# A change to a kernel

A Trainium2 kernel in Tile. Each change is traced through the code before it is run; then its result is given, and at the end why.

## The inputs

From the reference program:

~~~python
D_MODEL = 1024
BATCH = 1
SEQ = 256
DEPTH = 2
CTX_LEN = 256
GRID_W = 64
EPS = 1e-6
N_BRANCH = 4
BRANCH_W = 512
Q_BLOCK = 128
ROPE_BASE = 10000.0
MLA_HEADS = 8
MLA_NOPE = 64
MLA_ROPE = 32
MLA_V = 64
MLA_Q_RANK = 256
MLA_KV_RANK = 128
NA_HEADS = 8
NA_HEAD_DIM = 64
NA_WIN_R = 8
NA_WIN_C = 16
HY_WIDTH = 512
HY_ORDER = 2
HY_SHORT = 3
HY_EMB = 33
HY_FFN = 64
HY_TARGET = 1e-2
HY_FAST_DECAY_PCT = 0.3
HY_SLOW_DECAY_PCT = 1.5
GLA_HEADS = 4
GLA_DK = 64
GLA_DV = 128
GLA_GATE_RANK = 16
GLA_TAU = 16.0
GLA_CHUNK = 64
IN_TOTAL = (MLA_Q_RANK + MLA_KV_RANK + MLA_ROPE + MLA_HEADS * MLA_V
            + 4 * NA_HEADS * NA_HEAD_DIM + (HY_ORDER + 2) * HY_WIDTH
            + 2 * GLA_HEADS * GLA_DK + 2 * GLA_HEADS * GLA_DV + 2 * GLA_GATE_RANK
            + N_BRANCH * D_MODEL)
Z_NAMES = ('mla_z', 'na_z', 'hy_z', 'gla_z')
kernel_name = 'hybrid_parallel_mla_na_hyena_gla'
~~~

The reference program's inputs, by name, type and shape:

~~~text
x: float32 [1, 256, 1024]
c: float32 [1, 1024]
ctx: float32 [1, 256, 1024]
c_ctx: float32 [1024]
ada_w: float32 [2, 1024, 3072]
ada_b: float32 [2, 3072]
pre_g: float32 [2, 1024]
post_g: float32 [2, 1024]
w_in: float32 [2, 1024, 10688]
mla_q_norm: float32 [2, 256]
mla_w_uq: float32 [2, 256, 768]
mla_kv_norm: float32 [2, 128]
mla_w_ukv: float32 [2, 128, 1024]
na_rpb: float32 [2, 8, 15, 31]
hy_conv_w: float32 [2, 3, 1536]
hy_conv_b: float32 [2, 1536]
hy_pe_w1: float32 [2, 33, 64]
hy_pe_b1: float32 [2, 64]
hy_pe_freq: float32 [2, 2, 64]
hy_pe_w2: float32 [2, 64, 64]
hy_pe_b2: float32 [2, 64]
hy_pe_w3: float32 [2, 64, 2048]
hy_skip: float32 [2, 2, 512]
gla_wg2: float32 [2, 2, 16, 256]
gla_bg: float32 [2, 2, 256]
gla_norm: float32 [2, 128]
w_branch: float32 [2, 4, 512, 1024]
w_out: float32 [2, 1024, 1024]
~~~

## The kernel

This version passes the check below. Parts that the changes do not touch are left out, as marked.

~~~python
import math
from contextlib import ExitStack
import numpy as np
import concourse.bass as bass
import concourse.tile as tile
from concourse import mybir
F32 = mybir.dt.float32
F32R = mybir.dt.float32r
U8 = mybir.dt.uint8
AF = mybir.ActivationFunctionType
ALU = mybir.AluOpType
AX = mybir.AxisListType
P = 128
D = 1024
KT = D // P
SEQ = 256
CTX = 256
NTOK = CTX + SEQ
DEPTH = 2
GRID_W = 64
EPS = 1e-6
CHUNK = 64
# ... lines 23 to 36 left out
    for name, at in (
        [(z, _start(z)) for z in Z_NAMES]
        + [(f"na_{c}", _start("na_qkv") + 512 * i) for i, c in enumerate("qkv")]
        + [(f"hy_{c}", _start("hy_proj") + 512 * i) for i, c in enumerate(("x1", "x2", "u"))]
        + [("gla_qk", _start("gla_qk")), ("gla_v", _start("gla_v"))]
        + [(f"merge{i}", _start("merge") + 512 * i) for i in range(8)]
# ... lines 43 to 47 left out
for _n, _c in CHUNKS.items():
    CH_OFF[_n] = _o
    _o += D * len(_c)
W_TOTAL = _o
BY_CHANNEL = Z_NAMES + ("na_q", "na_k", "hy_x1", "hy_x2", "hy_u", "gla_qk")
# ... lines 53 to 59 stand in the diff
def _constants():
    f32 = np.float32
    out = {}
    out["ident"] = np.eye(P, dtype=f32)
    k = np.arange(128)[None, :] + 0.5
    j = np.arange(128)[:, None]
# ... lines 66 to 77 left out
    win = np.exp(-t_norm[:, None] * deltas[None, :]).astype(f32)
# ... lines 79 to 85 left out
    sign = np.repeat(np.array([-1.0, 1.0, -1.0, 1.0]), 8)
    sin = np.concatenate([np.zeros((CTX, 32)), np.sin(a4) * sign]).astype(f32)
    krt = np.stack([cos, sin])
    out["kr_tab"] = np.ascontiguousarray(krt[:, CTX:].reshape(2, 2, P, 32).transpose(2, 1, 0, 3))
    sc = 96.0 ** -0.5
    ev = np.concatenate([np.ones((64, NTOK)), cos.T, sin.T]) * sc
# ... lines 92 to 100 stand in the diff
    return out
def _pieces(w, k, n):
    b, rows, cols = w.shape
    return w.reshape(b, rows // (k * P), k, P, cols // n, n).transpose(0, 4, 1, 3, 2, 5).reshape(b, -1)
def _layout(x, c, ctx, c_ctx, ada_w, ada_b, pre_g, post_g, w_in, mla_q_norm, mla_w_uq, mla_kv_norm, mla_w_ukv, na_rpb,
            hy_conv_w, hy_conv_b, hy_pe_w1, hy_pe_b1, hy_pe_freq, hy_pe_w2, hy_pe_b2, hy_pe_w3, hy_skip, gla_wg2, gla_bg,
            gla_norm, w_branch, w_out):
    L = DEPTH
    f32 = np.float32
# ... lines 110 to 117 stand in the diff
        wi.append(_pieces(w_in[:, :, cols], *((KT, P) if name in BY_CHANNEL else (4, len(cols) // 2))))
    d["w_in"] = np.concatenate(wi, axis=1)
    d["w_branch"] = _pieces(w_branch.reshape(L * 4, 512, D), 4, 256).reshape(L, 4, 4, -1)
    d["w_out"] = _pieces(w_out, 4, 256).reshape(L, 8, -1)
    par = np.zeros((L, P, NPAR), f32)
    def put(name, a):
# ... lines 124 to 129 stand in the diff
    put("conv_b", hy_conv_b.reshape(L, 12, P).transpose(0, 2, 1))
    put("bg", gla_bg.reshape(L, 4, P).transpose(0, 2, 1))
    put("gla_norm", gla_norm[:, :, None])
    put("b1", hy_pe_b1[:, :, None])
    put("f1", hy_pe_freq[:, 0, :, None])
    put("b2", np.concatenate([hy_pe_b2, hy_pe_b2], axis=1)[:, :, None])
# ... lines 136 to 159 left out
    for r in range(2):
        wg[:, 16 * r : 16 * r + 16, r] = gla_wg2[:, r].reshape(L, 16, 2, P)
    d["wg2"] = wg
    return {k: np.ascontiguousarray(v) for k, v in d.items()}
TWO_PI = 2.0 * math.pi
PI_C1 = 6.28125
PI_C2 = float(np.float32(TWO_PI - PI_C1))
# ... lines 167 to 173 stand in the diff
class Block:
    def __init__(self, ctx, tc, dram, out):
        self.tc, self.nc, self.d, self.out = tc, tc.nc, dram, out
        pool = lambda name, bufs, **kw: ctx.enter_context(tc.tile_pool(name=name, bufs=bufs, **kw))
        self.const = pool("const", 1)
# ... lines 179 to 196 stand in the diff
        self.ab = [self.small.tile([P, 2, 2, KT], F32, tag=f"ab{l}", name=f"ab{l}") for l in range(DEPTH)]
    def spawn(self, gen, prio):
        t = Task(gen, prio, self.clock)
        i = len(self.tasks)
        while i and self.tasks[i - 1].prio > prio:
            i -= 1
        self.tasks.insert(i, t)
        return t
    def drive(self):
        while self.tasks:
            go, soon = None, None
            for t in self.tasks:
# ... lines 209 to 212 left out
                if t.ready <= self.clock:
                    go = t
                    break
                soon = t.ready if soon is None else min(soon, t.ready)
            if go is None:
                assert soon is not None, "tasks wait for one another"
# ... lines 219 to 229 left out
    def name(self, base):
        self.n += 1
        return f"{base}_{self.n}"
    def S(self, base="s", shape=(P, 512)):
        return self.s.tile(list(shape), F32, tag="s", name=self.name(base))
    def T(self, base="t", shape=(P, 512)):
        return self.tp.tile(list(shape), F32, tag="t", name=self.name(base))
    def M(self, base):
        return self.mg.tile([P, 2, 512], F32, tag="mg", name=self.name(base))
# ... lines 239 to 243 left out
    def t(self, cols, base="tiny"):
        return self.tiny.tile([P, cols], F32, tag=f"t{cols}", name=self.name(base))
    def ps(self, pool, base, shape=(P, 512)):
        return pool.tile(list(shape), F32, tag="ps", name=self.name(base))
    def mul(self, eng, out, a, b):
        eng.tensor_tensor(out=out, in0=a, in1=b, op=ALU.mult)
    def add(self, eng, out, a, b):
        eng.tensor_tensor(out=out, in0=a, in1=b, op=ALU.add)
    def sub(self, eng, out, a, b):
        eng.tensor_tensor(out=out, in0=a, in1=b, op=ALU.subtract)
    def stt(self, out, a, s, b, op0, op1):
        self.nc.vector.scalar_tensor_tensor(out=out, in0=a, scalar=s, in1=b, op0=op0, op1=op1)
    def ts(self, out, a, s1, op0, s2=None, op1=None, eng=None):
        kw = {} if op1 is None else {"op1": op1}
        (eng or self.nc.vector).tensor_scalar(out=out, in0=a, scalar1=s1, scalar2=s2, op0=op0, **kw)
    def mm(self, out, lhsT, rhs, start=True, stop=True, skip=False, cost=None):
        self.nc.tensor.matmul(out, lhsT, rhs, start=start, stop=stop, skip_group_check=skip)
        if cost is None:
            cols = 1
            for w in rhs.shape[1:]:
                cols *= w
# ... lines 265 to 273 stand in the diff
    def rstd(self, ss, cols, scale=1.0):
        nc = self.nc
        m, r = self.t(cols, "ms"), self.t(cols, "rstd")
        nc.gpsimd.tensor_scalar(out=m, in0=ss, scalar1=scale, scalar2=EPS, op0=ALU.mult, op1=ALU.add)
        nc.gpsimd.tensor_tensor(out=r, in0=m, in1=self.mhalf[:, :cols], op=ALU.pow)
        return r
    def split(self, hi, lo, src, lo_eng=None):
        self.nc.scalar.copy(hi, src)
        self.sub(lo_eng or self.nc.vector, lo, src, hi.bitcast(F32))
    def piece(self, src, k, n, spare=False):
        nc = self.nc
        raw = self.raw.tile([P, 1024], F32, tag="raw", name=self.name("raw"))
        nc.sync.dma_start(raw[:, : k * n], src.rearrange("(p f) -> p f", p=P))
        if spare:
            parts = [[self.s.tile([P, 512], F32R, tag="s", name=self.name("w")) for _ in range(2)] for _ in range(2)]
        else:
            parts = [self.wp.tile([P, 1024], F32R, tag=tag, name=self.name(tag)) for tag in ("wh", "wl")]
            parts = [(t[:, : k * n // 2], t[:, k * n // 2 : k * n]) for t in parts]
        out = []
        for f in range(2):
            hi, lo = (p[f] for p in parts)
            sl = slice(f * k * n // 2, (f + 1) * k * n // 2)
            nc.scalar.copy(hi, raw[:, sl])
            self.sub(nc.vector, lo, raw[:, sl], hi.bitcast(F32))
            out += [[t[:, i * n : i * n + n] for t in (hi, lo)] for i in range(k // 2)]
        return out
# ... lines 300 to 302 left out
    def w_tok(self, l, name, c, n=256):
        return self.rows([self.w_in(l, name, 2 * c + i, 4, n) for i in range(2)])
    @staticmethod
    def rows(halves):
        return sum(halves, []).__getitem__
    def hT(self, s, kt, a, b):
        hi, lo = self.h[s]
        return hi[:, kt, a:b], lo[:, kt, a:b]
    def tok(self, w, lhs, nk, s, base):
        ps = self.ps(self.pmm, base, (P, 2, 256))
        for i in range(2):
            for kt in range(nk):
                self.mm3(ps[:, i, :], lhs(s, kt, i * P, i * P + P), w(kt), kt == 0, kt == nk - 1)
                if kt % 2:
                    yield 0
        return ps
    def proj_chan(self, l, name, ct, streams):
        w = self.w_in(l, name, ct, KT, P)
        ps = self.ps(self.pmm, "pc")
# ... lines 322 to 327 left out
    def setup(self):
        nc, d = self.nc, self.d
        C = self.const
        cc = C.tile([P, KT, 2], F32, tag="cc", name="cc")
        nc.scalar.dma_start(cc, d["cc"])
        self.par = []
        self.mhalf = C.tile([P, 4], F32, tag="mhalf", name="mhalf")
        nc.gpsimd.memset(self.mhalf, -0.5)
        self.ones = C.tile([P, P], F32, tag="ones", name="ones")
        nc.gpsimd.memset(self.ones, 1.0)
        self.sv = C.tile([P, KT, 32], F32, tag="sv", name="sv")
        nc.gpsimd.memset(self.sv, 0.0)
        th = C.tile([P, KT, 2], F32, tag="th", name="th")
        nc.scalar.activation(th, cc, AF.Tanh, scale=0.5)
        self.ts(th, th, 0.5, ALU.mult, 0.5, ALU.add)
        self.mul(nc.vector, self.sv[:, :, 0:2], th, cc)
# ... lines 344 to 350 stand in the diff
            p = C.tile([P, NPAR], F32, tag=f"par{l}", name=f"par{l}")
            nc.scalar.dma_start(p, d["par"][l])
            self.par.append(p)
        self.ident = C.tile([P, P], F32, tag="ident", name="ident")
        nc.scalar.dma_start(self.ident, d["ident"])
        self.dft = C.tile([P, 8, P], F32, tag="dft", name="dft")
    def setup_rest(self):
        nc, d = self.nc, self.d
        C = self.const
        self.kr_tab = C.tile([P, 2, 2, 32], F32, tag="kr_tab", name="kr_tab")
        nc.scalar.dma_start(self.kr_tab, d["kr_tab"])
        self.causal = C.tile([P, 2, P], U8, tag="causal", name="causal")
        c32 = self.T("c32", (P, 2, P))
# ... lines 364 to 427 stand in the diff
        for half in range(2):
            sl = slice(half * 512, half * 512 + 512)
            pg = self.T("pg")
            nc.gpsimd.dma_start(pg, d["post_g"][l : l + 1, sl].to_broadcast([P, 512]))
            for s in streams:
                g = self.S("gate")
# ... lines 434 to 437 left out
    def norm_in(self, l, s, xt, delay=4.0):
        nc = self.nc
        yield delay
        v = 1 - s
        ab = self.ab[l]
        xn = []
        for i in range(2):
            ss = self.t(1, "ss")
            a = [self.T("xn"), self.T("xn")]
            ss2 = self.t(2, "ss2")
            for j in range(2):
                nc.scalar.activation(a[j], xt[j][:, i, :], AF.Square, accum_out=ss2[:, j : j + 1])
            self.add(nc.vector, ss, ss2[:, 0:1], ss2[:, 1:2])
            r = self.rstd(ss, 1, 1.0 / D)
# ... lines 452 to 462 stand in the diff
                for i in range(2):
                    self.tr(ps[:, kk, i * P : i * P + P], xn[i][kt // 4][:, (kt % 4) * P : (kt % 4) * P + P])
            h32 = self.T("h32", (P, 2, 256))
            for kk in range(2):
                a, b = (ab[:, v, i, 2 * q + kk : 2 * q + kk + 1] for i in (1, 0))
                if kk:
                    nc.scalar.activation(h32[:, kk, :], ps[:, kk, :], AF.Identity, scale=a, bias=b)
                else:
                    self.ts(h32[:, kk, :], ps[:, kk, :], a, ALU.mult, b, ALU.add)
            self.split(hi[:, 2 * q : 2 * q + 2, :], lo[:, 2 * q : 2 * q + 2, :], h32, nc.vector if q % 2 else nc.gpsimd)
            self.h[s] = (hi, lo)
            self.hq[s] = q + 1
            yield 1.0
    def sin_of(self, ps, l, bn, fn):
        nc = self.nc
        arg, k, r = (t[:, 0:256] for t in (self.S("arg"), self.S("argk"), self.S("argr")))
        self.ts(arg, ps, self.pp(l, bn), ALU.add, self.pp(l, fn), ALU.mult)
        self.ts(k, arg, 1.0 / TWO_PI, ALU.mult, MAGIC, ALU.add)
        self.ts(k, k, MAGIC, ALU.subtract)
        self.stt(r, k, -PI_C1, arg, ALU.mult, ALU.add)
        self.stt(arg, k, -PI_C2, r, ALU.mult, ALU.add)
        self.stt(r, k, -PI_C3, arg, ALU.mult, ALU.add)
        self.ts(r, r, PI_MAX, ALU.min, -PI_MAX, ALU.max)
        nc.scalar.activation(arg, r, AF.Sin)
        return arg
    def filter_mlp(self, l):
        nc, d = self.nc, self.d
        pos, w = self.S("pos"), self.S("w12")
        nc.scalar.dma_start(pos[:33, 0:256], d["pos"])
        nc.scalar.dma_start(w[:33, 0:64], d["w1"][l])
        nc.scalar.dma_start(w[:64, 64:192], d["w2"][l])
        return pos, w
    def filter_in(self, l, n):
        nc, d = self.nc, self.d
        w3 = []
        for dr in range(2):
            w3.append(self.S("w3"))
            col = (n * 2 + dr) * 512
            nc.sync.dma_start(w3[dr], d["w3"][l, :, col : col + 512])
        skip = self.S("skip")
        nc.scalar.dma_start(skip, d["skip"][l, n : n + 1, :].to_broadcast([P, 512]))
        return skip, w3
    def window(self):
        win = []
        for e in range(2):
            win.append(self.S("win"))
            self.nc.sync.dma_start(win[e], self.d["window"][e])
        return win
    def filters(self, l, loaded=None):
        nc, d = self.nc, self.d
        (pos, w), win, *more = loaded or (self.filter_mlp(l), None)
        yield 4.0
        ps = self.ps(self.pa, "f1")
        self.mm(ps[:64, 0:256], w[:33, 0:64], pos[:33, 0:256])
# ... lines 517 to 519 left out
        ps = self.ps(self.pa, "f2")
        self.mm(ps[:, 0:256], w[:64, 64:192], a1[:64])
        a2 = self.sin_of(ps[:, 0:256], l, "b2", "f2")
        hl = self.small.tile([P, 256], F32R, tag="a2", name=self.name("a2"))
        nc.scalar.copy(hl, a2)
        self.sub(nc.vector, hl[64:128], a2[64:128], hl.bitcast(F32)[64:128])
        a2 = hl.rearrange("p (j e) -> p e j", e=2)
        yield 6.0
        for n in range(2):
            f, ab = {}, {}
            win = win or self.window()
            skip, w3s = more[n] if more else self.filter_in(l, n)
            parts = []
            for dr in range(2):
                w3 = w3s[dr]
                hi, lo = self.F("w3h", F32R, "gh"), self.F("w3l", F32R, "gl")
                nc.scalar.copy(hi, w3)
                nc.gpsimd.memset(lo[64:128].bitcast(F32), 0.0)
                self.sub(nc.vector, lo[:64], w3[:64], hi.bitcast(F32)[:64])
                parts.append((hi, lo))
# ... lines 540 to 582 left out
    def zgate(self, l, name, outs, merge_tiles=False):
# ... lines 584 to 603 left out
        ps = self.ps(self.pa, "sc")
# ... lines 605 to 615 left out
        pp = self.ps(self.pt, "pt", (P, 4, P))
# ... lines 617 to 624 left out
    def attention(self, outs, qk, v, bias, ys, g, ct):
        last = None
        for s in outs:
            nk = 256 if s == 0 else 512
            units, pts = [], []
            for h in range(2):
                pt = [self.T("pt", (P, 2, 256)) for _ in range(nk // 256)]
                for i in range(2):
                    yield lambda: sum(not u.done for u in self.units) < 3
                    q, k = qk(h, s * 256 + i * P, nk)
                    u = self.spawn(self.unit(q, k, nk, bias[h][:, i, :] if s == 1 and bias is not None else None,
                                             [t[:, :, i * P : i * P + P] for t in pt]), 0)
                    self.units = [w for w in self.units if not w.done] + [u]
                    units.append(u)
                    yield 0
                pts.append(pt)
            last = self.spawn(self.values(units, pts, v, ys, g, ct, s), 0)
# ... lines 642 to 649 stand in the diff
                self.mm(py[64 * h : 64 * h + 64, 0:256], v(b, ct * P + 64 * h, ct * P + 64 * h + 64), pts[h][b // 2][:, b % 2, :],
                        b == 0, b == nb - 1, cost=0.22)
        sl = slice(s * 256, s * 256 + 256)
        self.gated(ys, ct, py[:, 0:256], g()[ct][:, sl], sl)
        yield 2.5
    def gated(self, ys, ct, src, g, sl):
        nc = self.nc
# ... lines 657 to 662 stand in the diff
        xt, kr, junk = self.T("xt"), self.T("kr"), self.T("junk")
        ss = self.t(2, "lss")
        if full:
            nc.scalar.activation(junk[:, 0:256], ps[:, 0:256], AF.Square, scale=1.0 / 16, accum_out=ss[:, 0:1])
# ... lines 667 to 681 left out
        sl = slice(tt * P, tt * P + P)
# ... lines 683 to 694 left out
    def mla(self, l, outs, g, ys):
# ... lines 696 to 702 left out
        ks = [self.S("ke"), self.S("ko")]
# ... lines 704 to 707 left out
        for tt in range(4):
# ... lines 709 to 715 left out
        for ct in range(4):
# ... lines 717 to 723 left out
            qs = []
# ... lines 725 to 761 left out
    def na(self, l, outs, qs, ks, v, g, ys):
        nc, d = self.nc, self.d
        for ct in range(4):
            bias = []
            for h in range(2):
                b = self.T("nab", (P, 2, 256))
                nc.gpsimd.dma_start(b, d["na_bias"][l, 2 * ct + h])
                bias.append(b)
            yield lambda: len(ks) > ct
            yield 1.5
            yield from self.attention(outs, lambda h, t0, nk: (qs[ct][h][:, t0 : t0 + P], ks[ct][:, 0:nk]), v, bias, ys, g, ct)
        yield lambda: all(t.done for t in self.pvs)
    def short_conv(self, l, which, ps, ct, outs, keep=False):
# ... lines 775 to 784 left out
    def hyena_in(self, l, name, which, outs, o):
        nc = self.nc
        ys = []
# ... lines 788 to 813 left out
    def hyena(self, l, outs, u, x1, g2, ys):
        nc = self.nc
        for n in range(2):
# ... lines 817 to 821 left out
            for s in outs:
# ... lines 823 to 863 left out
                else:
                    sl = slice(s * 256, s * 256 + 256)
# ... lines 866 to 893 left out
    def gla(self, l, outs, qkv, g, ys):
# ... lines 895 to 924 left out
        ss = {}
        for tt in o:
# ... lines 927 to 929 left out
        for tt in o:
# ... lines 931 to 944 left out
    def gla_dir(self, p, r, outs, la, q, k, v, o):
# ... lines 946 to 975 left out
        ps = self.ps(self.pt, "ktp", (P, 4, P))
        for tt in range(4):
# ... lines 978 to 982 left out
        for par in range(2):
            for c in order[:-1]:
                if c % 2 != par:
                    continue
                rows = slice(64 * par, 64 * par + 64)
# ... lines 988 to 994 left out
        for n, c in enumerate(order[:-1]):
            src = kv[c % 2][:, (c // 2) * P : (c // 2) * P + P]
# ... lines 997 to 1008 left out
        for s in outs:
# ... lines 1010 to 1012 left out
            for i in range(2):
                tt = 2 * s + i
                for h in range(2):
                    self.mm(ps[:, i, h, :], kt_[:, tt * P : tt * P + P], qp[h][:, tt * P : tt * P + P])
            nc.vector.copy_predicated(at.rearrange("p i h t -> p (i h) t"), self.causal[:, r, :].unsqueeze(1).to_broadcast([P, 4, P]),
                                      ps.rearrange("p i h t -> p (i h) t"))
            yield 0.5
# ... lines 1020 to 1026 stand in the diff
                    self.mm(po[:, i, h, :], at[:, i, h, :], v(tt, (2 * p + h) * P, (2 * p + h) * P + P), i == 0 and h == 0, False, skip=True)
            for i in range(2):
                tt = 2 * s + i
                for cc in range(2):
                    c = 2 * tt + cc
# ... lines 1032 to 1035 left out
            for i in range(2):
                dst = o[2 * s + i][:, 2 * p * P : 2 * p * P + 2 * P]
                src = po[:, i].rearrange("p h t -> p (h t)")
# ... lines 1039 to 1043 left out
    def merge_gates(self, l, i, c, outs):
        w = self.w_tok(l, f"merge{2 * i + c // 2}", c % 2)
        gates = {}
        for s in outs:
            ps = yield from self.tok(w, self.hT, KT, s, "pj")
# ... lines 1049 to 1069 stand in the diff
        if s not in mT:
            mT[s] = (self.hp.tile([P, KT, 256], F32R, tag=f"hh{s}", name=self.name("mh")),
                     self.hp.tile([P, KT, 256], F32R, tag=f"hl{s}", name=self.name("ml")))
        hi, lo = mT[s]
        for i in range(2):
            ps = self.ps(self.pt, "mt", (P, 4, P))
            for kk in range(4):
                self.tr(ps[:, kk, :], merged[s, half][:, i, kk * P : kk * P + P])
            hv, lv = hi[:, 4 * half : 4 * half + 4, i * P : i * P + P], lo[:, 4 * half : 4 * half + 4, i * P : i * P + P]
            nc.scalar.activation(hv, ps, AF.Copy, scale=0.25)
# ... lines 1080 to 1143 stand in the diff
        if l == 0:
            self.rest = self.spawn(self.ada_rest(), 2)
        gates = yield from self.gate_list(l, 0, (0, 1), outs)
        yield lambda: mla.done
# ... lines 1148 to 1153 left out
        for c in (2, 3):
            gates = yield from self.gate_list(l, 0, (c,), outs)
            yield from self.merge_list(l, 0, (c,), gates, ys, merged, True)
        ys = self.ytiles()
        box[0], box[1] = ys
        gz["gla"] = yield from self.zgate(l, "gla_z", outs)
        gates = yield from self.gate_list(l, 3, range(4), outs)
# ... lines 1161 to 1172 left out
        gz["na"] = yield from self.zgate(l, "na_z", outs)
        gates = yield from self.gate_list(l, 2, range(4), outs)
        yield lambda: hy.done
        yield from self.merge_list(l, 2, range(4), gates, ysh, merged, False)
        vs = yield from self.tok_values(l, "na_v")
# ... lines 1178 to 1206 stand in the diff
        gates = {}
# ... lines 1208 to 1241 stand in the diff
        self.spawn(layers(), 5)
        with self.tc.manual_schedule(engines={mybir.EngineType.PE}):
            self.drive()
# ... lines 1245 to 1258 left out
~~~

## The check

Each version is built for the chip and then run in the instruction-level simulator with its race detector on. The run must end, and the outputs must be finite and agree with the reference within bounds. A version can fail by a data race, a semaphore race, a deadlock, NaN or inf, wrong values, a read of memory that it has not written, or a refusal by the build. The simulator fills memory that was never written with NaN and refuses most reads of bytes that still belong to an earlier tile. Tile gives a tile its slot at its first write; tiles of one tag take their slots in the order in which the code first writes them, while other ready work may be reordered; a deadlock over slots is found when the kernel is built. The race detector takes semaphore waits and drains, with what follows from them, as order. Queue order serves between TensorE's matmuls and transposes, except in the row-tile case below; on another engine it does not order a compute instruction's write after an earlier compute instruction's read, whatever the distance. It also counts as data races, when nothing orders them, two engines on one PSUM bank and 32-partition quadrant, reads included; two matmuls from different row tiles of one tiling mode into one bank and quadrant; and two Pool instructions in which different Q7 cores both read or both write the same 16 partitions, the cores being counted from each operand's start partition. A wait on an engine's compute instruction covers its earlier compute instructions. Most reads of SBUF or PSUM bytes last written under another tensor's name are refused, padding included.

## Change 1, to the kernel above

~~~diff
--- before.py
+++ after.py
@@ -53,7 +53,7 @@
 PAR = {}
 _o = 0
 for _n, _w in (("pre_g", 8), ("q_norm", 2), ("kv_norm", 1), ("conv_w", 36), ("conv_b", 12), ("bg", 4), ("gla_norm", 1),
-               ("b1", 1), ("f1", 1), ("b2", 1), ("f2", 1)):
+               ("b1", 1), ("f1", 1), ("b2", 1), ("f2", 1), ("ada_b", 16), ("sel", 2)):
     PAR[_n] = (_o, _w)
     _o += _w
 NPAR = _o
@@ -92,9 +92,6 @@
     od = np.concatenate([cos.T, sin.T, np.ones((64, NTOK))]) * sc
     out["q_tab"] = np.ascontiguousarray(np.stack([ev, od], axis=1)[:, :, CTX:].astype(f32))
     out["q_ctx"] = np.ascontiguousarray(np.stack([ev, od], axis=1)[:, :, 0].astype(f32))
-    m = np.ones((P, NTOK), f32)
-    m[:, ::CHUNK] = 0
-    out["scan_mask"] = m
     a, b = np.arange(P)[:, None], np.arange(P)[None, :]
     same = a // CHUNK == b // CHUNK
     out["causal"] = np.stack([same & (a <= b), same & (a >= b)], axis=1).astype(f32)
@@ -110,8 +107,8 @@
     d = {}
     d["xin"] = np.concatenate([ctx[0], x[0]], axis=0).reshape(4, P, D)
     d["cc"] = np.stack([c[0].reshape(KT, P).T, c_ctx.reshape(KT, P).T], axis=2)
-    d["ada_w"] = ada_w
-    d["ada_b"] = np.repeat(ada_b.reshape(L, 3, 4, 256), 32, axis=2)
+    d["ada_w"] = ada_w.reshape(L, 2, 4, P, 3, 4, 256).transpose(0, 4, 5, 1, 3, 2, 6)
+    d["gate_b"] = np.stack([ada_b[:, 2 * D :]] * 2, axis=1)
     d["post_g"] = post_g
     wi = []
     for name, cols in CHUNKS.items():
@@ -124,6 +121,8 @@
         o, w = PAR[name]
         par[:, : a.shape[1], o : o + w] = a
     put("pre_g", pre_g.reshape(L, KT, P).transpose(0, 2, 1))
+    put("ada_b", ada_b[:, : 2 * D].reshape(L, 16, P).transpose(0, 2, 1))
+    put("sel", np.stack([(np.arange(P) % 32 == v)[None].repeat(L, 0) for v in range(2)], axis=2))
     put("q_norm", mla_q_norm.reshape(L, 2, P).transpose(0, 2, 1))
     put("kv_norm", mla_kv_norm.reshape(L, 1, P).transpose(0, 2, 1))
     put("conv_w", hy_conv_w.reshape(L, 3 * 12, P).transpose(0, 2, 1))
@@ -167,7 +166,7 @@
 PI_C3 = float(np.float32(TWO_PI - PI_C1 - PI_C2))
 PI_MAX = 3.1415925
 MAGIC = 12582912.0
-ADA_AT, ADA_STEP = (5.5, 30.0), 1.5
+ADA_AT = (6.0, 9.0, 18.0, 21.0, 29.0, 32.0, 35.0, 38.0)
 class Task:
     def __init__(self, gen, prio, ready):
         self.gen, self.prio, self.ready, self.cond, self.done = gen, prio, ready, None, False
@@ -179,18 +178,17 @@
         self.small = pool("small", 1)
         self.hp = pool("hp", 1)
         self.mg = pool("mg", 4)
-        self.raw = pool("raw", 2)
+        self.raw = pool("raw", 3)
         self.wp = pool("wp", 4)
         self.gt = pool("gt", 8)
         self.gy = pool("gy", 4)
         self.s = pool("s", 20)
-        self.tp = pool("tp", 14)
+        self.tp = pool("tp", 15)
         self.tiny = pool("tiny", 6)
         self.dr = pool("dr", 1, space=bass.MemoryType.DRAM)
-        self.pmm = pool("pmm", 3, space=bass.MemoryType.PSUM)
-        self.pa = pool("pa", 2, space=bass.MemoryType.PSUM)
+        self.pmm = pool("pmm", 2, space=bass.MemoryType.PSUM)
+        self.pa = pool("pa", 4, space=bass.MemoryType.PSUM)
         self.pt = pool("pt", 2, space=bass.MemoryType.PSUM)
-        self.py = pool("py", 1, space=bass.MemoryType.PSUM)
         self.n = 0
         self.clock = 0.0
         self.tasks = []
@@ -265,9 +263,9 @@
             cost = cols / 2400 if rhs.dtype == F32R else 4 * max(cols, 64) / 2400
         self.clock += cost
     def mm3(self, out, l, r, start, stop):
-        self.mm(out, l[0], r[0], start=start, stop=False)
-        self.mm(out, l[0], r[1], start=False, stop=False)
-        self.mm(out, l[1], r[0], start=False, stop=stop)
+        self.mm(out, l[0], r[0], start, False, skip=True)
+        self.mm(out, l[0], r[1], False, False, skip=True)
+        self.mm(out, l[1], r[0], False, stop, skip=True)
     def tr(self, out, in_):
         self.nc.tensor.transpose(out, in_, self.ident)
         self.clock += 0.107
@@ -344,7 +342,7 @@
         self.filt = [self.dr.tile([2, 4, P, 512], F32, tag=f"filt{l}", name=f"filt{l}") for l in range(DEPTH)]
         self.gate = [self.dr.tile([2, D], F32, tag=f"gate{l}", name=f"gate{l}") for l in range(DEPTH)]
         self.xres = self.dr.tile([4, P, D], F32, tag="xres", name="xres")
-    def ident_load(self):
+    def load_first(self):
         nc, d = self.nc, self.d
         C = self.const
         for l in range(DEPTH):
@@ -364,64 +362,69 @@
         nc.scalar.dma_start(c32, d["causal"])
         nc.gpsimd.tensor_copy(self.causal, c32)
         self.scan_mask = C.tile([P, NTOK], F32, tag="scan_mask", name="scan_mask")
-        nc.scalar.dma_start(self.scan_mask, d["scan_mask"])
+        nc.gpsimd.memset(self.scan_mask, 1.0)
+        nc.gpsimd.memset(self.scan_mask[:, ::CHUNK], 0.0)
         self.q_ctx = C.tile([P, 2], F32, tag="q_ctx", name="q_ctx")
         nc.scalar.dma_start(self.q_ctx, d["q_ctx"])
     def pp(self, l, name, i=0, rows=P):
         o, _ = PAR[name]
         return self.par[l][:rows, o + i : o + i + 1]
-    def ada_load(self, l, part, kt, first):
-        src = self.d["ada_w"][l, kt * P : (kt + 1) * P, part * D : (part + 1) * D]
-        if not first or part == 0 and kt < 2:
-            r = self.raw.tile([P, D], F32, tag="raw", name=self.name("adaw"))
-            self.nc.sync.dma_start(r, src)
-            return r[:, 0:512], r[:, 512:1024]
-        r = self.wp.tile([P, D], F32, tag=("wh", "wl")[kt % 2], name=self.name("adaw"))
-        self.nc.sync.dma_start(r, src)
-        return r[:, 0:512], r[:, 512:1024]
-    def ada(self, l, part, pieces=None):
-        nc, d = self.nc, self.d
-        rows = self.small.tile([P, 256], F32, tag=f"rows{part}", name=self.name("rows"))
-        nc.gpsimd.dma_start(rows, d["ada_b"][l, part])
-        for kt in range(KT):
-            if pieces:
-                w = pieces[kt]
-                yield max(0.0, ADA_AT[part] + ADA_STEP * kt - self.clock)
-            else:
-                w = self.ada_load(l, part, kt, False)
-                yield 7.0
-            if kt == 0 or not pieces:
-                ps = self.ps(self.pmm if pieces else self.pa, "ada")
-            for j in range(4):
-                self.mm(ps[32 * j : 32 * j + 32, 0:256], self.sv[:, kt, :], w[j // 2][:, (j % 2) * 256 : (j % 2) * 256 + 256],
-                        kt == 0 or not pieces, kt == KT - 1 or not pieces, skip=True, cost=0.16)
-            if kt == KT - 1 or not pieces:
-                self.add(nc.vector, rows, rows, ps[:, 0:256])
-            if not pieces:
-                yield 5.0
+    def ada_load(self, l, part, j, half, tile):
+        self.nc.sync.dma_start(tile, self.d["ada_w"][l, part, j, half].rearrange("p k n -> p (k n)"))
+        return tile
+    def ada_raw(self):
+        return self.raw.tile([P, 1024], F32, tag="raw", name=self.name("adaw"))
+    def ada_mm(self, half, w, ps, start, stop):
+        for g in range(4):
+            self.mm(ps[32 * g : 32 * g + 32, 0:256], self.sv[:, 4 * half + g, :], w[:, g * 256 : g * 256 + 256], start, stop, skip=True, cost=0.13)
+    def ada_sum(self, l, part, j, rows):
+        nc = self.nc
+        o, _ = PAR["sel"]
+        sel = self.par[l][:, o : o + 2]
+        ps = self.ps(self.pt, "adat")
         if part == 2:
-            for v in range(2):
-                for j in range(4):
-                    nc.gpsimd.dma_start(self.gate[l][v, j * 256 : j * 256 + 256], rows[32 * j + v : 32 * j + v + 1, :])
+            self.mm(ps[0:2, 0:256], sel, rows)
+            t = self.T("gb")
+            nc.gpsimd.dma_start(t[0:2, 0:256], self.d["gate_b"][l, :, j * 256 : j * 256 + 256])
+            self.add(nc.vector, t[0:2, 256:512], ps[0:2, 0:256], t[0:2, 0:256])
+            nc.gpsimd.dma_start(self.gate[l][:, j * 256 : j * 256 + 256], t[0:2, 256:512])
             return
-        yield 1.0
-        ps = self.ps(self.pt, "adat")
         for b in range(2):
-            self.tr(ps[:, b * P : b * P + P], rows[:, b * P : b * P + P])
-        view = ps[:, 0:256].rearrange("p (b j w) -> p j b w", b=2, j=4)
-        for v in range(2):
-            dst = self.ab[l][:, v, part, :].rearrange("p (j b) -> p j b", j=4)
-            src = view[:, :, :, v]
-            if part == 0:
-                nc.vector.tensor_copy(dst, src)
-            else:
-                o, w = PAR["pre_g"]
-                pre = self.par[l][:, o : o + w].rearrange("p (j b) -> p j b", j=4)
-                self.stt(dst, src, 1.0, pre, ALU.add, ALU.mult)
-        yield 1.0
+            self.mm(ps[:, 2 * b : 2 * b + 2], rows[:, b * P : b * P + P], sel)
+        dst = self.ab[l][:, :, part, 2 * j : 2 * j + 2]
+        cols = lambda name, i: self.par[l][:, PAR[name][0] + i : PAR[name][0] + i + 2].unsqueeze(1).to_broadcast([P, 2, 2])
+        self.add(nc.vector, dst, ps[:, 0:4].rearrange("p (b v) -> p v b", b=2), cols("ada_b", 8 * part + 2 * j))
+        if part == 1:
+            self.stt(dst, dst, 1.0, cols("pre_g", 2 * j), ALU.add, ALU.mult)
+    def ada_first(self, pieces):
+        for j in range(4):
+            for part in range(2):
+                yield max(0.0, ADA_AT[2 * j + part] - self.clock)
+                ps = self.ps(self.pa, "ada")
+                for half in range(2):
+                    self.ada_mm(half, pieces[j, part, half], ps, half == 0, half == 1)
+                rows = self.T("rows")
+                self.nc.vector.tensor_copy(rows[:, 0:256], ps[:, 0:256])
+                yield 0.8
+                self.ada_sum(0, part, j, rows[:, 0:256])
+            self.abq[0] = j + 1
     def ada_rest(self):
         for l, part in ((0, 2), (1, 0), (1, 1), (1, 2)):
-            yield from self.ada(l, part)
+            for j in range(4):
+                rows = self.small.tile([P, 256], F32, tag="rows", name=self.name("rows"))
+                for half in range(2):
+                    w = self.ada_load(l, part, j, half, self.ada_raw())
+                    yield 7.0
+                    ps = self.ps(self.pa, "ada")
+                    self.ada_mm(half, w, ps, True, True)
+                    if half:
+                        self.add(self.nc.vector, rows, rows, ps[:, 0:256])
+                    else:
+                        self.nc.vector.tensor_copy(rows, ps[:, 0:256])
+                    yield 5.0
+                self.ada_sum(l, part, j, rows)
+            if l == 1 and part == 1:
+                self.abq[1] = 4
     def gates(self, l, streams):
         nc, d = self.nc, self.d
         out = {s: [] for s in streams}
@@ -452,11 +455,13 @@
             for j in range(2):
                 self.ts(a[j], xt[j][:, i, :], r, ALU.mult)
             xn.append(a)
-        yield lambda: self.ab_done[l]
         hi = self.hp.tile([P, KT, 256], F32R, tag=f"hh{s}", name=self.name("hh"))
         lo = self.hp.tile([P, KT, 256], F32R, tag=f"hl{s}", name=self.name("hl"))
         yield 5.0
         for q in range(4):
+            if self.abq[l] <= q:
+                yield lambda: self.abq[l] > q
+                yield 0.8
             ps = self.ps(self.pt, "ht", (P, 2, 256))
             for kk in range(2):
                 kt = 2 * q + kk
@@ -642,8 +647,8 @@
             self.pvs.append(last)
         return last
     def values(self, units, pts, v, ys, g, ct, s):
-        yield lambda: all(u.done for u in units)
-        py = self.ps(self.py, "y")
+        yield lambda: all(u.done for u in units) and g()
+        py = self.ps(self.pa, "y")
         nb = 2 * len(pts[0])
         for b in range(nb):
             for h in range(2):
@@ -657,6 +662,19 @@
         y = self.T("y32")
         self.mul(nc.vector, y[:, sl], src, g)
         self.split(ys[0][ct][:, sl], ys[1][ct][:, sl], y[:, sl], nc.gpsimd)
+    def latent_in(self, l, ws, streams, outs, lats):
+        ps = {2 * s + i: self.ps(self.pa if s and len(streams) > 1 else self.pmm, "pa") for s in streams for i in range(2)}
+        for q in range(4):
+            for tt in ps:
+                yield lambda: self.hq[tt // 2] > q
+                if q == 0 and tt % 2 == 0:
+                    yield 1.5
+                for a, b in ((0, 224), (224, 448)) if tt // 2 in outs else ((256, 448),):
+                    for kt in (2 * q, 2 * q + 1):
+                        w = [t[:, a % 224 : a % 224 + b - a] for t in ws[1 - a // 224](kt)]
+                        self.mm3(ps[tt][:, a:b], self.hT(tt // 2, kt, tt % 2 * P, tt % 2 * P + P), w, kt == 0, kt == KT - 1)
+        for tt in ps:
+            lats.append(self.spawn(self.latents(l, ps[tt], tt, tt // 2 in outs), 0))
     def latents(self, l, ps, tt, full):
         nc = self.nc
         s = tt // 2
@@ -1020,7 +1038,7 @@
         yield 4.0
         for s in outs:
             at = ats[s]
-            po = self.ps(self.py, "go", (P, 2, 2, P))
+            po = self.ps(self.pa, "go", (P, 2, 2, P))
             for i in range(2):
                 tt = 2 * s + i
                 for h in range(2):
@@ -1049,21 +1067,17 @@
             gates[s] = self.G("gt", (P, 2, 256))
             self.nc.scalar.activation(gates[s], ps, AF.Tanh, scale=0.5)
         return gates
-    def merge(self, l, i, c, gates, ys, merged, first, after=None):
-        nc, d = self.nc, self.d
-        w = self.rows([self.piece(d["w_branch"][l, i, c], 4, 256)])
-        for s in gates:
-            lhs = lambda s, kt, a, b: [y[kt][:, s * 256 + a : s * 256 + b] for y in ys]
-            ps = yield from self.tok(w, lhs, 4, s, "br")
-            dst = merged[s, c // 2][:, :, (c % 2) * 256 : (c % 2) * 256 + 256]
-            g = gates[s]
-            if first:
-                self.stt(dst, g, 1.0, ps, ALU.add, ALU.mult)
-            else:
-                self.stt(g, g, 1.0, ps, ALU.add, ALU.mult)
-                self.add(nc.gpsimd if after is None else nc.vector, dst, dst, g)
-            if after:
-                after(s)
+    def branch_w(self, l, i, c):
+        return self.rows([self.piece(self.d["w_branch"][l, i, c], 4, 256)])
+    def merge_one(self, w, s, c, g, ys, merged, first, eng=None):
+        lhs = lambda s, kt, a, b: [y[kt][:, s * 256 + a : s * 256 + b] for y in ys]
+        ps = yield from self.tok(w, lhs, 4, s, "br")
+        dst = merged[s, c // 2][:, :, (c % 2) * 256 : (c % 2) * 256 + 256]
+        if first:
+            self.stt(dst, g, 1.0, ps, ALU.add, ALU.mult)
+        else:
+            self.stt(g, g, 1.0, ps, ALU.add, ALU.mult)
+            self.add(eng or self.nc.gpsimd, dst, dst, g)
     def turn_merged(self, s, half, merged, mT):
         nc = self.nc
         yield 2.5
@@ -1080,64 +1094,69 @@
             self.stt(lv, ps, 0.25, hv.bitcast(F32), ALU.mult, ALU.subtract)
             yield 0.3
         yield 1.6
-    def project_out(self, l, outs, mT, turns, done):
+    def project_out(self, l, streams, mT, turns, gate):
         nc, d = self.nc, self.d
-        o = {}
-        ss = {(s, i): self.t(4, "pss") for s in outs for i in range(2)}
-        ws = [self.rows([self.piece(d["w_out"][l, 2 * c + i], 4, 256, c > 1) for i in range(2)]) for c in range(4)]
-        for s in outs:
-            for c in range(4):
-                yield lambda: turns[s, 0].done and turns[s, 1].done
-                if c % 2 == 0:
-                    o[s, c // 2] = self.M("o")
-                lhs = lambda s, kt, a, b: [t[:, kt, a:b] for t in mT[s]]
-                ps = yield from self.tok(ws[c], lhs, KT, s, "wo")
-                for i in range(2):
-                    junk = self.T("junk")
-                    nc.scalar.activation(junk[:, 0:256], ps[:, i, :], AF.Square, accum_out=ss[s, i][:, c : c + 1])
-                nc.vector.tensor_copy(o[s, c // 2][:, :, (c % 2) * 256 : (c % 2) * 256 + 256], ps)
-            done(s, [o[s, 0], o[s, 1]], [ss[s, 0], ss[s, 1]])
-    def residual(self, l, s, o, ss, gate):
-        nc, d = self.nc, self.d
-        for i in range(2):
-            tt = 2 * s + i
-            s1 = self.t(1, "ss")
-            nc.vector.tensor_reduce(out=s1, in_=ss[i], axis=AX.X, op=ALU.add)
-            r = self.rstd(s1, 1, 1.0 / D)
-            for half in range(2):
-                sl = slice(half * 512, half * 512 + 512)
-                x = self.T("x")
-                nc.gpsimd.dma_start(x, (d["xin"] if l == 0 else self.xres)[tt][:, sl])
-                y = o[half][:, i, :]
-                self.stt(y, y, r, gate[half], ALU.mult, ALU.mult)
-                self.add(nc.gpsimd if half else nc.vector, y, y, x)
-                if l == DEPTH - 1:
-                    nc.sync.dma_start(self.out[i][:, sl], y)
-                elif s == 1:
-                    nc.gpsimd.dma_start(self.xres[tt][:, sl], y)
+        ws = {c: self.rows([self.piece(d["w_out"][l, 2 * c + i], 4, 256, c > 1) for i in range(2)]) for c in (2, 3, 0, 1)}
+        for s in streams:
+            o = {}
+            for i in range(2):
+                tt = 2 * s + i
+                ss = self.t(2, "pss")
+                x = [self.T("x") for _ in range(2)]
+                for half in range(2):
+                    nc.gpsimd.dma_start(x[half], (d["xin"] if l == 0 else self.xres)[tt][:, half * 512 : half * 512 + 512])
+                if i == 0:
+                    ps = {half: self.ps(self.pmm, "wo") for half in (1, 0)}
+                for step in (0, 1) if i == 0 else ((0, 1),):
+                    for half in (1, 0):
+                        if i:
+                            ps[half] = self.ps(self.pmm, "wo")
+                        for k in (step,) if i == 0 else step:
+                            yield lambda: turns[s, k].done
+                            for c in range(2):
+                                for kt in range(4 * k, 4 * k + 4):
+                                    self.mm3(ps[half][:, c * 256 : c * 256 + 256], [t[:, kt, i * P : i * P + P] for t in mT[s]],
+                                             ws[2 * half + c](kt), kt == 0, kt == KT - 1)
+                                    if kt % 2:
+                                        yield 0
+                        if i == 0 and step == 0:
+                            continue
+                        if i == 0:
+                            o[half] = self.M("o")
+                        junk = self.T("junk")
+                        nc.scalar.activation(junk, ps[half], AF.Square, accum_out=ss[:, half : half + 1])
+                        self.mul(nc.vector, o[half][:, i, :], ps[half], gate[s][half])
+                s1 = self.t(1, "ss")
+                self.add(nc.vector, s1, ss[:, 0:1], ss[:, 1:2])
+                r = self.rstd(s1, 1, 1.0 / D)
+                for half in (1, 0):
+                    sl = slice(half * 512, half * 512 + 512)
+                    y = o[half][:, i, :]
+                    self.stt(y, y, r, x[half], ALU.mult, ALU.add)
+                    if l == DEPTH - 1:
+                        nc.sync.dma_start(self.out[i][:, sl], y)
+                    elif s == 1:
+                        nc.gpsimd.dma_start(self.xres[tt][:, sl], y)
+            if l < DEPTH - 1:
+                self.spawn(self.norm_in(l + 1, s, [o[0], o[1]]), 0)
     def layer(self, l):
         nc, d = self.nc, self.d
         outs = (0, 1) if l < DEPTH - 1 else (1,)
         merged = {}
         self.units, self.pvs = [], []
-        ws = [self.w_tok(l, "A", c, 224) for c in range(2)]
         self.cqT = [self.S("cqT"), self.S("cqT")]
         self.ckvT, self.rotT, self.glrT = self.S("ckvT"), self.S("rotT"), self.S("glrT")
         lats = []
-        for tt in range(4):
-            full = tt // 2 in outs
-            ps = self.ps(self.pmm, "pa")
-            for a, b in ((0, 224), (224, 448)) if full else ((256, 448),):
-                for kt in range(KT):
-                    yield lambda: self.hq[tt // 2] > kt // 2
-                    w = [t[:, a % 224 : a % 224 + b - a] for t in ws[a // 224](kt)]
-                    self.mm3(ps[:, a:b], self.hT(tt // 2, kt, tt % 2 * P, tt % 2 * P + P), w, kt == 0, kt == KT - 1)
-            lats.append(self.spawn(self.latents(l, ps, tt, full), 0))
+        ws = [self.w_tok(l, "A", c, 224) for c in (1, 0)]
+        for g in ((0, 1),) if l == 0 else ((1,), (0,)):
+            a = self.spawn(self.latent_in(l, ws, g, outs, lats), 0)
+            if g[0] in outs:
+                yield lambda: a.done
         gz = {}
         ys = self.ytiles()
         def start_mla():
-            yield lambda: all(t.done for t in lats)
-            yield from self.mla(l, outs, lambda: gz["mla"], ys)
+            yield lambda: len(lats) == 4 and all(t.done for t in lats)
+            yield from self.mla(l, outs, lambda: gz.get("mla"), ys)
         mla = self.spawn(start_mla(), 1)
         gz["mla"] = yield from self.zgate(l, "mla_z", outs, True)
         qkv = yield from self.gla_in(l, outs)
@@ -1178,29 +1197,22 @@
         qs, ks = [], []
         ysn = self.ytiles()
         self.units, self.pvs = [], []
-        na = self.spawn(self.na(l, outs, qs, ks, vs, lambda: gz["na"], ysn), 1)
+        na = self.spawn(self.na(l, outs, qs, ks, vs, lambda: gz.get("na"), ysn), 1)
         yield from self.na_qk(l, outs, qs, ks)
         gates = yield from self.gate_list(l, 1, range(4), outs)
         yield lambda: na.done
         mT, turns = {}, {}
         gate = self.gates(l, outs)
-        yield from self.merge_list(l, 1, (0,), gates, ysn, merged, False)
-        for half in range(2):
-            def after(s):
-                turns[s, half] = self.spawn(self.turn_merged(s, half, merged, mT), 0)
-            yield from self.merge_list(l, 1, (2 * half + 1,), gates, ysn, merged, False, after)
-            if half == 0:
-                yield from self.merge_list(l, 1, (2,), gates, ysn, merged, False)
+        wb = [self.branch_w(l, 1, c) for c in range(4)]
+        for s in outs[::-1]:
+            for c in range(4):
+                yield from self.merge_one(wb[c], s, c, gates[c][s], ysn, merged, False, nc.vector)
+                if c % 2:
+                    turns[s, c // 2] = self.spawn(self.turn_merged(s, c // 2, merged, mT), 0)
         if l == 0:
             yield lambda: self.rest.done
-            self.ab_done[1] = True
         self.h, self.hq = {}, [0, 0]
-        self.norms = []
-        def done(s, o, ss):
-            self.residual(l, s, o, ss, gate[s])
-            if l < DEPTH - 1:
-                self.norms.append(self.spawn(self.norm_in(l + 1, s, o), 0))
-        yield from self.project_out(l, outs, mT, turns, done)
+        yield from self.project_out(l, outs[::-1], mT, turns, gate)
         if l == 0:
             self.spawn(self.filters(1), 2)
     def gate_list(self, l, i, cs, outs):
@@ -1208,34 +1220,42 @@
         for c in cs:
             gates[c] = yield from self.merge_gates(l, i, c, outs)
         return gates
-    def merge_list(self, l, i, cs, gates, ys, merged, first, after=None):
+    def merge_list(self, l, i, cs, gates, ys, merged, first):
         for c in cs:
-            yield from self.merge(l, i, c, gates[c], ys, merged, first, after)
+            w = self.branch_w(l, i, c)
+            for s in gates[c]:
+                yield from self.merge_one(w, s, c, gates[c][s], ys, merged, first)
     def main(self):
         nc, d = self.nc, self.d
         self.setup()
-        self.h, self.hq = {}, [0, 0]
-        self.ab_done = [False, False]
+        self.h, self.hq, self.abq = {}, [0, 0], [0, 0]
         loaded = [self.filter_mlp(0)]
-        self.ident_load()
-        pieces = [[self.ada_load(0, 0, kt, True) for kt in range(KT)]]
-        loaded += [self.window(), self.filter_in(0, 0), self.filter_in(0, 1)]
-        nc.sync.dma_start(self.dft, d["dft"])
+        self.load_first()
+        pieces = {}
+        def ada(j, alloc):
+            for part in range(2):
+                for half in range(2):
+                    pieces[j, part, half] = self.ada_load(0, part, j, half, alloc(half))
+        early = lambda half: self.wp.tile([P, 1024], F32, tag=("wh", "wl")[half], name=self.name("adaw"))
+        ada(0, early)
         xt = {}
         for s in range(2):
             for j in range(2):
                 xt[s, j] = self.M("x0")
                 nc.sync.dma_start(xt[s, j], d["xin"][2 * s : 2 * s + 2, :, j * 512 : j * 512 + 512].rearrange("t p n -> p t n"))
-        pieces.append([self.ada_load(0, 1, kt, True) for kt in range(KT)])
-        def first_ada():
-            for part in range(2):
-                yield from self.ada(0, part, pieces[part])
-                if part == 0:
-                    self.setup_rest()
-            self.ab_done[0] = True
-        self.spawn(first_ada(), 0)
+        ada(1, early)
+        loaded += [self.window(), self.filter_in(0, 0), self.filter_in(0, 1)]
+        nc.sync.dma_start(self.dft, d["dft"])
+        def later():
+            yield 8.0
+            for j in (2, 3):
+                ada(j, lambda half: self.ada_raw())
+            yield from self.ada_first(pieces)
+            self.setup_rest()
+        self.spawn(later(), 0)
+        for s in range(2):
+            self.spawn(self.norm_in(0, s, [xt[s, 0], xt[s, 1]], 12.0), 0)
         self.spawn(self.filters(0, loaded), 1)
-        self.norms = [self.spawn(self.norm_in(0, s, [xt[s, 0], xt[s, 1]], 20.0), 0) for s in range(2)]
         def layers():
             for l in range(DEPTH):
                 yield from self.layer(l)
~~~

### Trace

1. The hunks, in order.
- PAR gains `ada_b` (16 columns) and `sel` (2); `_constants` drops `scan_mask`; `_layout` re-cuts `ada_w` and adds `gate_b`.
- Pools: `raw` 2→3, `tp` 14→15, `pmm` 3→2, `pa` 2→4, `py` removed.
- `mm3` passes `skip=True` on all three matmuls.
- `scan_mask` is built by two Pool memsets.
- The ada code is rewritten: `ada_load`, `ada_mm`, `ada_sum`, `ada_first`, `ada_rest`.
- `norm_in` waits per q on `abq`; `values` waits on `g()` and takes `pa`; `po` takes `pa`.
- New `latent_in` goes by q over the A projection.
- `merge` is split into `branch_w` and `merge_one`; `project_out` is rewritten with `residual` folded in.
- `layer` and `main` are reordered; streams go in `outs[::-1]`.

2. PSUM space. Before: 3 + 2 + 2 + 1 = 8 banks. After: 2 + 4 + 2 = 8. It fits.

3. ada indices. Row half·512 + g·128 + p of `ada_w` lands at `[l, part, j, half, p, g, n]`, and `ada_mm` multiplies it with `self.sv[:, 4 * half + g, :]`, kt = 4·half + g. Output partitions are 32g to 32g+31, so each g is its own quadrant and its own start flag clears only that quadrant. `sel` is 1 where p % 32 == v, so `rows.T @ sel` sums the four quadrants. The other 30 columns of `sv` are memset to 0, so all 128 rows are written and finite. For j = 3, part 1, b = 1, the bias column is 8 + 6 + 1 = 15, channel 1024 + 768 + 128 + p: correct. In `ada_sum` both small matmuls use start in one bank, but neither is added to afterwards, so the cleared bits do no harm.

4. Gate path: `ps[0:2]` is read by VectorE, `t[0:2, 0:256]` comes by DMA first, and `t[0:2, 256:512]` is written before the outgoing DMA. Bytes and names agree.

5. `scan_mask`: two memsets on the same 128 partitions, so each Q7 core meets only its own partitions, and the overlap is a tracked dependency. Is `setup_rest` too late for `kr_tab`? `abq[0] = 4` is set with no yield before `self.setup_rest()`, so no latent task can run in between.

6. Slots at the start. Early ada tiles: 2 j × 2 parts give 4 `wh` and 4 `wl`, exactly 4 slots each. Layer 0 then wants four A pieces, each with `raw`, `wh` and `wl`. Can raw block? The A pieces' `wh`/`wl` come free as the j = 0 and j = 1 matmuls finish, and those need no `raw`. The eight later raw tiles follow and are consumed in the written order. No cycle.

7. `norm_in` tiles: 8 `xn`, against 15 slots, leave 7 for `rows` and `h32`, each released soon after its use. Closed.

8. `latent_in`, accumulation. The loop is `for q`, `for tt`, `for a, b in ((0, 224), (224, 448))`, `for kt in (2 * q, 2 * q + 1)`, with start `kt == 0` and one tile `ps[tt]` of 512 fp32, one bank. The output covers all 128 partitions. Trip by trip for tt = 0 in layer 0:
- q = 0, columns 0:224: kt 0 starts, kt 1 adds. The group is still open.
- q = 0, columns 224:448: kt 0 starts. That is a second start in the same bank and quadrants.
- q = 1, columns 0:224: kt 2 arrives with start False.

Does the second start harm the first group? The Trainium skill's PSUM page says a first matmul clears the written bits, not the data, over the whole 2 KiB bank in the quadrants it writes, and that two groups open at once there cannot both use it: the earlier group's next matmul overwrites instead of adding. So the first kt 2 product overwrites columns 0:224, setting their bits again; the later kt 2 and kt 3 products then add. The sums of kt 0 and kt 1 are lost. Columns 224:448 keep everything, since no start follows theirs.

9. Is there a rescue? Before the change, group (0, 224) ran all eight kt before (224, 448) began, so the second start came after the first sum was complete. Now they interleave. `mm3` passes `skip=True`, which turns off the group check, so nothing refuses it. No memset or other start restores the bits. The simulator follows the written bits. Layer 0 has both streams in `outs`, so all four tt lose two of eight kt in the columns the first weight half covers; layer 1 does so for stream 1.

10. `project_out`, i = 0. For step 0, each half runs c = 0 with kt 0 to 3, then c = 1 with kt 0 to 3, `kt == 0` starting each in columns c·256 of the same bank. Step 1 then adds c = 0 with kt 4: its bits were cleared by the c = 1 start, so kt 4 overwrites and kt 0 to 3 are lost in columns 0:256 of both halves. For i = 1, c = 0 runs k = 0, c = 1 runs k = 0, then k = 1: the same order `for k … for c`, with the same loss. Half the contraction is missing in half of the output channels, and the squares for the norm are taken from it.

11. Contrast: `po` in the GLA code starts only at `i == 0 and h == 0`, the form that keeps several groups in one bank safe. `tok` finishes one `i` before the next, so its two starts are sequential and harmless.

12. Slots in layer 1: `latent_in` for stream 0 takes two `pmm` tiles while the layer goes on to `zgate`, and `pmm` has two slots. If `proj_chan` yields in mid-tile, its open tile plus two latent tiles would be three, with PE in code order, and the build could find a cycle. The yields of `proj_chan` are in lines left out, so this is possible but not established.

13. Remaining reads: `x` in `project_out` is loaded by DMA before use, `wb` takes four `wh`/`wl` pairs in four slots, and `mT` is dropped only after its stream's matmuls. `values` waiting on `g()` only delays.

14. Weighing. The cleared partial sums in steps 8 and 10 are certain on every schedule, finite, and large: a quarter of the latent contraction and half of the output projection. The slot cycle of step 12 would come earlier, at the build, but hangs on unseen lines. The expected outcome is finite outputs outside the bounds.

Verdict before the run: it gives wrong values (chance of passing: 4 in 100).

### Result

The version deadlocked.

~~~text
DeadlockException: Deadlock detected!
Tile wh_1818_10522 (needed by I-10524, InstTensorCopy from kernel.py::294) is waiting for a slot of tag 'wh' of pool 'wp' (bufs=4); all of that tag's slots are held by wh_1722_10074, wh_1725_10082, wh_1778_10303, wh_1813_10486.
Tile raw_1875_10734 (needed by I-10735, InstDMACopy from kernel.py::284) is waiting for a slot of tag 'raw' of pool 'raw' (bufs=3); all of that tag's slots are held by raw_1817_10520, raw_1836_10593, raw_1846_10639.
Tile pa_1784_10327 (needed by I-10356, InstMatmult from kernel.py::258) is waiting for a slot of tag 'ps' of pool 'pmm' (bufs=2); all of that tag's slots are held by pa_1783_10326, pc_1780_10309.
If the tiles on a line above must be live at the same time, raise bufs= for their tag or give some of them another tag.
  line 1275, in kernel: with tile.TileContext(nc, schedule_with_timeline_sim=True) as tc:
~~~

## Trying a fix

Step 12 found it: pc_1780 and pa_1783 hold both pmm slots, and pa_1784 (I-10356) precedes pc_1780's end on PE; wh_1818 and raw_1875 queue behind. Stream 0 alone must draw from pa, which has four slots. Steps 8 and 10's second starts are mended too.

~~~diff
--- before.py
+++ after.py
@@ -664,5 +664,5 @@
         self.split(ys[0][ct][:, sl], ys[1][ct][:, sl], y[:, sl], nc.gpsimd)
     def latent_in(self, l, ws, streams, outs, lats):
-        ps = {2 * s + i: self.ps(self.pa if s and len(streams) > 1 else self.pmm, "pa") for s in streams for i in range(2)}
+        ps = {2 * s + i: self.ps(self.pa if s == len(streams) - 1 else self.pmm, "pa") for s in streams for i in range(2)}
         for q in range(4):
             for tt in ps:
@@ -673,5 +673,5 @@
                     for kt in (2 * q, 2 * q + 1):
                         w = [t[:, a % 224 : a % 224 + b - a] for t in ws[1 - a // 224](kt)]
-                        self.mm3(ps[tt][:, a:b], self.hT(tt // 2, kt, tt % 2 * P, tt % 2 * P + P), w, kt == 0, kt == KT - 1)
+                        self.mm3(ps[tt][:, a:b], self.hT(tt // 2, kt, tt % 2 * P, tt % 2 * P + P), w, kt == 0 and a != 224, kt == KT - 1)
         for tt in ps:
             lats.append(self.spawn(self.latents(l, ps[tt], tt, tt // 2 in outs), 0))
@@ -1117,5 +1117,5 @@
                                 for kt in range(4 * k, 4 * k + 4):
                                     self.mm3(ps[half][:, c * 256 : c * 256 + 256], [t[:, kt, i * P : i * P + P] for t in mT[s]],
-                                             ws[2 * half + c](kt), kt == 0, kt == KT - 1)
+                                             ws[2 * half + c](kt), kt == 0 and c == 0, kt == KT - 1)
                                     if kt % 2:
                                         yield 0
~~~

Layer 1's stream 0 now leaves both pmm slots to the channel projections. The two pa tiles meet filters(1), which likely needs at most two of the four, the old size of pa. One start per bank clears both column groups before either accumulates, so no partial sum is lost. PSUM stays at eight banks. A later slot cycle in left-out lines of layer 1, hidden until now, is the main risk. Chance of passing: 73 in 100.

The patched version deadlocked.

~~~text
DeadlockException: Deadlock detected!
Tile ha_2070_11386 (needed by I-11387, InstTensorTensor from kernel.py::249) is waiting for a slot of tag 'gl' of pool 'gy' (bufs=4); all of that tag's slots are held by gl_1773_10297, gl_1774_10298, gl_1775_10299, hd_2046_11327.
Tile gh_1772_10296 (needed by I-11546, InstTensorCopy from kernel.py::279) is waiting for a slot of tag 'gh' of pool 'gy' (bufs=4); all of that tag's slots are held by gh_1769_10293, gh_1770_10294, gh_1771_10295, hd_2069_11378.
Tile wh_2137_11928 (needed by I-11930, InstTensorCopy from kernel.py::294) is waiting for a slot of tag 'wh' of pool 'wp' (bufs=4); all of that tag's slots are held by wh_2114_11775, wh_2118_11809, wh_2122_11843, wh_2125_11851.
[cut]
~~~

### A second try, on top of the first

The first fault is gone: no pmm line shows in the printed part, which is cut. A slot cycle behind it now appears. gh_1769 to gh_1771 and gl_1773 to gl_1775 are layer 1's branch tiles, written by `gated` and kept for the merge. hd_2069 and hd_2046 hold the fourth slots; hd and ha are likely temporaries of `filters(1)`, which takes `gh` and `gl` through `self.F`. ha_2070 waits for a gl slot, gh_1772 for hd_2069's. The merge frees the branch tiles only after `mla.done`, which needs gh_1772. In the change, layer 1 no longer runs the A projection in line, so attention, at priority 0 and 1, overtakes the filters at 2. The repair makes layer 1's `start_mla` wait for that task; more gy slots would cost space in SBUF.

~~~diff
--- before.py
+++ after.py
@@ -1156,5 +1156,5 @@
         ys = self.ytiles()
         def start_mla():
-            yield lambda: len(lats) == 4 and all(t.done for t in lats)
+            yield lambda: len(lats) == 4 and all(t.done for t in lats) and (l == 0 or self.filt_task.done)
             yield from self.mla(l, outs, lambda: gz.get("mla"), ys)
         mla = self.spawn(start_mla(), 1)
@@ -1215,5 +1215,5 @@
         yield from self.project_out(l, outs[::-1], mT, turns, gate)
         if l == 0:
-            self.spawn(self.filters(1), 2)
+            self.filt_task = self.spawn(self.filters(1), 2)
     def gate_list(self, l, i, cs, outs):
         gates = {}
~~~

All filter instructions now stand before the first branch tile write of layer 1, so the four gh and four gl slots serve the filters first and the branch tiles afterwards. The filters likely wait on nothing that mla produces, so the new wait closes no ring of tasks. Risks are an s or gt slot cycle with the gla tiles made meanwhile, a further cycle in the cut message, and numeric faults not yet reached by a run. Chance of passing: 68 in 100.

The patched version passed the check.

The run confirms that no slot cycle is left and that the outputs are in bounds; no chip ran it. It cures both cycles but orders more than the `gy` cycle asks for: all of layer 1's `mla` waits, although only the writes in `gated` take branch tiles. A wait in `values`, before it takes `py`, would order less, but the `pt` tiles would be held meanwhile: four for each of four `ct`, against 15 `tp` slots. That `filters(1)` owns hd and ha is a guess at left-out lines. No run tested the start-flag hunks alone. "must draw from pa": a wait could serve too.

## Why change 1 failed

The rule that decides, a waiting tile with all slots of its tag held, comes from the messages. Before the change the A loop stood inline in `layer` with three `pmm` slots, so `zgate` could not start before its matmuls were written. The change took away both: two slots, and in layer 1 a wait (`yield lambda: a.done`) only `if g[0] in outs`.

The second fault follows the same rule in `gy`: tiles kept until a later merge and temporaries of another task (by the guess above, those of `filters(1)`) share four slots of a tag. With those slots, the task with the temporaries has to be written out before the kept tiles fill them or after the merge frees them; more slots or another tag would be another way out. Nothing printed enforced that order before the change either; it likely rested on the timing of the tasks.

On a chip. The build stops while the instructions are being ordered, so no program exists and nothing reaches a chip.

The trace in hindsight. Step 12 reached the place and the three-tiles-for-two-slots count. It then made the cycle depend on `proj_chan` yielding in mid-tile and left it as merely possible, so step 14 ranked it below wrong values.

Printed lines go further. `latent_in` holds both tiles over four trips, each behind `yield lambda: self.hq[tt // 2] > q`, while `norm_in` raises `hq` one q at a time with `yield 1.0`. The layer, not waiting for stream 0, can open another `pmm` tile (`pc`, or `tok`'s with its `yield 0`) in a gap between two trips, when both tiles are held. A tile that the layer first writes in such a gap makes a cycle even if `proj_chan` never yields in mid-tile. In the first run the numbers show the other order: `pc_1780` was opened before `pa_1783`, which is the case that step 12 named.

No step counted the `gy` slots that the filters and the branch tiles of layer 1 share; the second run showed that cycle.

Steps 8 to 10 hold by the PSUM page, but no run showed that outcome. The patched version lacks that fault: its starts carry `and a != 224` in `latent_in` and `and c == 0` in `project_out`.

To carry over. When a change moves a loop into a spawned task or cuts the pool that the loop draws from, count the tiles that the task holds across its yields together with any tile that the unwaiting caller can open, for every layer and stream group. Then count the slots in other pools of the tasks that can now meet.
